# A change to a kernel

A Trainium2 kernel in raw Bass. Each change is traced through the code before it is run; then its result is given, and at the end why.

## The inputs

From the reference program:

~~~python
D_MODEL = 1024
BATCH = 1
SEQ = 256
DEPTH = 2
HEAD_DIM = 64
MIX_WIDTH = D_MODEL
N_HEADS_A = (MIX_WIDTH // 2) // (2 * HEAD_DIM)
DV_A = 2 * HEAD_DIM
N_HEADS_B = (MIX_WIDTH // 2) // HEAD_DIM
DILATED_PATTERNS = ((128, 1), (512, 4), (2048, 16))
N_HEADS_C = (MIX_WIDTH // 2) // HEAD_DIM
MOBA_BLOCK = 256
MOBA_TOPK = 3
MOBA_Q_CHUNK = 16
N_HEADS_D = (MIX_WIDTH // 2) // HEAD_DIM
FORGET_BIAS_INIT = 4.0
Q_BLOCK = 128
NUM_BUCKETS = 32
MAX_DISTANCE = 128
N_BIAS_HEADS = max(N_HEADS_A + N_HEADS_B, N_HEADS_C)
D_FF = -(-8 * D_MODEL // (3 * 256)) * 256
LN_EPS = 1e-5
DEEPNORM_ALPHA = (2 * DEPTH) ** 0.25
DEEPNORM_BETA = (8 * DEPTH) ** -0.25
ATTN_SCALE = HEAD_DIM ** -0.5
AB_SIZES = [N_HEADS_A * 2 * HEAD_DIM, N_HEADS_A * 2 * HEAD_DIM, N_HEADS_A * DV_A,
            N_HEADS_B * HEAD_DIM, N_HEADS_B * HEAD_DIM, N_HEADS_B * HEAD_DIM]
CD_SIZES = [N_HEADS_C * HEAD_DIM] * 3 + [N_HEADS_D * HEAD_DIM] * 3 + [N_HEADS_D]
IN_AB = sum(AB_SIZES)
NA_KH = 8
def setup_inputs(seed=0):
    out = dict(first_inputs(seed))
    for name, value in second_inputs(seed + 1).items():
        if name != "x":
            out[name + "_2"] = value
    return out
def setup_inputs(seed=0):
    import zlib
    import numpy as np
    out = dict(_drawn_inputs(seed))
    spreads = {}
    factors = {'b_ada': 3.955,
     'diff_subln_g': 8.0,
     'forget_b': 32.056,
     'b_ada_2': 2.797,
     'norm_g_2': 8.0,
     'qk_norm_g_2': 8.0,
     'na_rpb_2': 8.0,
     'wa_sink_2': 8.0}
    for name, (base, spread) in spreads.items():
        noise = np.random.default_rng([zlib.crc32(name.encode()), seed]).standard_normal(out[name].shape)
        drawn = base * np.exp(spread * noise) if base else spread * noise
        out[name] = jnp.asarray(drawn.astype(out[name].dtype))
    for name, factor in factors.items():
        out[name] = (out[name] * factor).astype(out[name].dtype)
    return out
~~~

## The kernel

This version passes the check below. Parts that the changes do not touch are left out, as marked.

~~~python
from contextlib import ExitStack
import numpy as np
import concourse.bass as bass
from concourse import mybir
F32 = mybir.dt.float32
F32R = mybir.dt.float32r
ALU = mybir.AluOpType
ACT = mybir.ActivationFunctionType
AX = mybir.AxisListType
P = 128
D = 1024
NT = D // P
T = 256
DFF = 2816
NF = DFF // P
DEPTH = 2
HD = 64
# ... lines 18 to 20 left out
SPLIT = 4
RAW = 4
ALPHA = (2 * DEPTH) ** 0.25
# ... lines 24 to 37 left out
def shape_constants():
# ... lines 39 to 42 left out
    half = np.arange(P) // HD
# ... lines 44 to 86 left out
class Tally:
    def __init__(self, sem, credit=0):
        self.sem, self.total, self.credit = sem, credit, credit
    def take(self, n):
        at = self.total
        self.total += n
        return at
# ... lines 94 to 104 left out
def each(eng, lo, hi, unroll, body, chain=None, links=0):
    for s in range(lo, hi):
        body(At(None, s, 1, 1))
class Chain:
    def __init__(self, eng, sem):
        self.eng, self.sem, self.k, self.reg, self.per = eng, sem, 0, None, 0
# ... lines 111 to 119 left out
    def wait(self, k):
        self.eng.wait_ge(self.sem, self.reg * self.per + k if self.reg is not None else k)
    def link(self, ins):
        self.wait(self.mark(ins))
class Chunk:
    def __init__(self, n, kind, weight, k0, kt, c0, cw, order):
        self.n, self.kind, self.weight = n, kind, weight
        self.k0, self.kt, self.c0, self.cw, self.order = k0, kt, c0, cw, order
        self.pieces = []
class Piece:
    def __init__(self, g, chunk, k0, kt):
        self.g, self.chunk, self.k0, self.kt = g, chunk, k0, kt
class Stage:
    def __init__(self, kind, *, ada=None, bias=None, bias_in=None, chunks=None, diff=None,
                 first=None, gain=None, gain_b=None, gate=None, groups=None, h_wait=None, half=None, hidden=None,
                 hi=None, host=None, items=None, koff=None, ktile=None, last_ln=None, layer=None, hosted=None,
# ... lines 136 to 142 stand in the diff
        self.hi, self.host, self.items, self.koff, self.ktile = hi, host, items, koff, ktile
        self.last_ln, self.layer, self.hosted, self.mm, self.n = last_ln, layer, hosted, mm, n
        self.name, self.nblk, self.need, self.normed, self.o_wait, self.out = name, nblk, need, normed, o_wait, out
        self.pairs, self.q_in, self.qoff, self.qtile, self.ready = pairs, q_in, qoff, qtile, ready
        self.rmm, self.ro, self.root, self.rows, self.sums, self.scale = rmm, ro, root, rows, sums, scale
# ... lines 148 to 154 stand in the diff
class Item:
    def __init__(self, what, chunk, grp, host, n):
        self.what, self.chunk, self.grp, self.host, self.n = what, chunk, grp, host, n
class Rows:
    def __init__(self, chunks, host, grp):
        self.chunks, self.host, self.grp = chunks, host, grp
class Half:
    def __init__(self, n, p, qt, nb, q, k, qoff, koff, vblk, vcol, vw, vrow, bias, sink, diff, out):
        self.n, self.p, self.qt, self.nb, self.q, self.k = n, p, qt, nb, q, k
        self.qoff, self.koff, self.vblk, self.vcol, self.vw, self.vrow = qoff, koff, vblk, vcol, vw, vrow
# ... lines 165 to 167 left out
class Step:
    def __init__(self, g, u, host, gg, ug, more=None):
        self.g, self.u, self.host, self.gg, self.ug, self.more = g, u, host, gg, ug, more
# ... lines 171 to 174 left out
def _build(nc, ctx, a, c, out):
    def sem(name):
        return ctx.enter_context(nc.semaphore(name))
    def sb(name, shape, dt=F32):
        return ctx.enter_context(nc.sbuf_tensor(name, shape, dt))
    X = sb("X", [P, NT, 2 * T])
# ... lines 181 to 185 left out
    T1 = sb("tmp1", [P, 2, 2 * T])
    T2 = sb("tmp2", [P, 2, 2 * T])
    RB = sb("rstd", [P, 2 * T])
    ident = sb("ident", [P, P])
    ones = sb("ones", [P, P])
    head_sum = sb("head_sum", [P, 32])
    rotate = sb("rotate", [P, P])
    SILU_C = sb("silu_c", [P, 24])
    C_COLS = sb("c_cols", [P, 24])
    B1 = sb("b_ada_cols", [P, 2, 48])
    B2 = sb("b_ada2_cols", [P, 2, 72])
    G_COLS = sb("gain_cols", [P, 112])
    E_COLS = sb("head_gain_cols", [P, 9])
    AD = [sb("ada0", [P, 48, 1]), sb("ada1", [P, 48, 1]), sb("ada2", [P, 72, 2]), sb("ada3", [P, 72, 2])]
    GS = sb("gain_scale", [P, NT, 2])
    ACC = sb("ada_partial", [P, 2, 2, AW])
    EPS = sb("eps", [P, 2])
    SINK = sb("sink", [P, 16])
    LAM = sb("lam", [P, 8])
    FB = sb("forget_bias", [8, 1])
    FH = sb("forget_hi", [P, KC, 8], F32R)
    FL = sb("forget_lo", [P, KC, 8], F32R)
    NSINK = sb("neg_sink", [P, 16])
    MX = sb("min_part", [P, 4])
    NM = sb("neg_max", [P, 4])
    ZERO = sb("zero_bias", [P, 1])
# ... lines 212 to 217 stand in the diff
        size = 4 * int(np.prod(shape[1:]))
        if at is None:
            at = used["at"]
            used["at"] = at + (size + 31) // 32 * 32
        return nc.alloc_sbuf_tensor_at(name, shape, dt, offset=at)
    AH = region("hidden_hi", [P, NF, 2 * T], F32R)
    AL = region("hidden_lo", [P, NF, 2 * T], F32R)
    used["at"] = base
# ... lines 226 to 231 left out
    o_at = used["at"]
# ... lines 233 to 239 left out
    assert used["at"] <= nc.sbuf_usable_end and base + 2 * NF * 2 * T * 4 <= nc.sbuf_usable_end
    used["at"] = base
    XIN = region("x_rows", [P, 2, D])
    ROWS = [region(f"rows{k}", [n, P]) for k, n in enumerate((120, 72, 72, 112, 9))]
# ... lines 244 to 256 left out
    SQUARES = [T1[:, 0, :], T1[:, 1, :], T2[:, 0, :], T2[:, 1, :]]
# ... lines 258 to 265 left out
    BANK = [ctx.enter_context(nc.psum_tensor(f"bank{b}", [P, 512], F32)) for b in range(8)]
    PAIR = [(BANK[0], BANK[1]), (BANK[2], BANK[3])]
    B_T, B_STAT, B_ADA = (BANK[4], BANK[5]), BANK[6], BANK[7]
# ... lines 269 to 275 left out
    piece_used = Tally(sem("piece_used"), SPLIT)
    ada_used, ada_sum, ada_out = sem("ada_used"), sem("ada_sum"), sem("ada_out")
    ev_act, ev_dve = Tally(sem("evac_act"), 2), Tally(sem("evac_dve"), 2)
    const_in, rows_in, setup_mm = sem("const_in"), sem("rows_in"), sem("setup_mm")
    tokens_in = sem("tokens_in")
    cond_in, ctx_in, ctx_mm, ctx_done = sem("cond_in"), sem("ctx_in"), sem("ctx_turned"), sem("ctx_done")
    TURN_BANKS = (3, 4, 5, 6)
    setup_act, t5_rows, region_free = sem("x_turned"), sem("t5_rows_ready"), sem("lambda_done")
    skew_out, skew_src, na_out = sem("skew_out"), sem("skew_src"), sem("na_out")
    silu_done, cols_done = sem("silu_done"), sem("cols_done")
    lam_sum, lam_exp = sem("lambda_sums"), sem("lambda_exp")
# ... lines 287 to 295 stand in the diff
    fg_x, fg_abs, fg_exp = sem("forget_logit"), sem("forget_abs"), sem("forget_exp")
    fg_cum, fg_sel = sem("forget_cum"), sem("forget_select")
    fg_in, fg_hi, fg_lo, fg_mm = sem("forget_in"), sem("forget_hi_done"), sem("forget_lo_done"), sem("forget_logits")
    qn_sq, qn_sums, qn_root = Tally(sem("qknorm_sq")), Tally(sem("qknorm_sums")), Tally(sem("qknorm_root"))
    qn_rstd, qn_mm, qn_read = Tally(sem("qknorm_rstd")), Tally(sem("qknorm_mm")), Tally(sem("qknorm_read"), 2)
    spread_in = sem("spread_in")
    scores, nmax = Tally(sem("scores")), Tally(sem("neg_max_ready"))
    exp_done, sink_done = Tally(sem("exp_done"), 4), Tally(sem("sink_exp_done"))
    scaled, probs = Tally(sem("row_scale_ready")), Tally(sem("probs_ready"))
    second = Tally(sem("second_map_scaled"))
    turned, copied = Tally(sem("probs_turned")), Tally(sem("turned_copied"), 2)
    pv_done, o_done = Tally(sem("pv_done")), Tally(sem("o_done"), 2)
# ... lines 308 to 310 left out
    credited = [piece_used, ev_act, ev_dve, h_ready, act32, stat_mm, act_ready,
                 exp_done, copied, o_done, qn_read]
    CHUNKS, PIECES, GROUPS, ADA = [], [], [], []
    W = {"ada": [a["w_ada"][0], a["w_ada"][1], a["w_ada_2"][0], a["w_ada_2"][1]]}
# ... lines 315 to 317 left out
    def chunk(kind, w, k0, kt, c0, cw=CW, order=None):
        ch = Chunk(len(CHUNKS), kind, w, k0, kt, c0, cw, order)
# ... lines 320 to 341 left out
        ch = chunk("a", view(W["ada"][m]), AK * (k % AG), AK, AW * (k // AG), AW, order=(m, k // AG))
# ... lines 343 to 361 left out
        return QB[:, t, :] if t < 8 else KB[:, t - 8, :]
    def place(t):
        r = [r for r in range(4) if t in ROUNDS[r]][0]
        return r, ROUNDS[r].index(t)
    def item_tiles(it):
        kind = it.what[0]
        return [12] if kind == "kv" else [(0 if kind == "q" else 8) + it.what[1] + j for j in range(2)] \
# ... lines 369 to 375 stand in the diff
        add("ada", chunks=[ada_chunk() for _ in range(n)], hosted=len(ADA))
    def need(ada, last):
        n = sum(ADA_CHUNKS[:ada]) + D // CW * (last + 1)
        assert n <= len(ADA), (n, len(ADA))
        return n // AG
    def mod(kind, ada, shift, scale, n, gain=None, gain_b=None, last_ln=False):
        s = add(kind, ada=ada, shift=shift, scale=scale, n=n, gain=gain, gain_b=gain_b, last_ln=last_ln,
                need=None if last_ln else need(ada, max(shift, scale)))
        if kind != "mod":
            s.x = x_ready.total
            s.stat_in, s.stat = stat_in.take(8), stat_mm.take(8)
            s.rstd = rstd_sq.take(1)
            if kind == "rms":
                s.quarters, s.spread, s.copied = rstd_in.take(1), rstd_mm.take(4), rstd_cp.take(2)
            if kind == "ln":
                s.mean, s.cen = mean_mm.take(1), centred.take(8)
        if kind == "ln":
            s.x_out = x_ready.take(1)
        if not last_ln:
            s.src = mod_src.take(8) if kind != "mod" else None
            s.hi, s.h = mod_hi.take(8), h_ready.take(8)
            s.xn = x_norm.take(8) if kind == "ln" else None
    def ffn(w_in, w_out, n, ada, gate, half, hosted, first, bare=(), twice=()):
        steps, host = [], hosted
        for s in range(NF // 2):
            g = chunk("g", view(w_in), 0, KC, CW * s)
            a1 = ada_chunk() if host and s not in bare and len(ADA) < sum(ADA_CHUNKS) else None
            u = chunk("g", view(w_in), 0, KC, DFF + CW * s)
            more = ada_chunk() if s in twice else None
            steps.append(Step(g=g, u=u, host=a1, gg=group("act"), ug=group("dve"), more=more))
        done = len(ADA) if steps[-1].host is None and host else None
        add("ffn_in", hosted=done, n=n, steps=steps, silu=silu_g.take(11), a32=act32.take(11), hi=act_hi.take(11),
            ready=act_ready.take(11), host=host)
        groups = []
        for m in range(4):
            cs = [chunk("g", view(w_out), k, min(KC, NF - k), CW * m) for k in range(0, NF, KC)]
            groups.append(Rows(chunks=cs, host=ada_chunk() if steps[-1].host and m < 3 else None,
# ... lines 413 to 426 stand in the diff
        for c0, what in items:
            if what[0] == "forget":
                st.items.append(Item(what=what, chunk=None, grp=None, host=None, n=n))
            else:
                ch = chunk("g", view(w), 0, KC, c0)
                host = ada_chunk() if len(st.items) < hosted else None
                st.items.append(Item(what=what, chunk=ch, grp=group("act"), host=host,
                                     n=q_n if what[0] == "q" else n))
        st.done = ev_act.total
        if layer >= 2:
            st.sq, st.sums, st.root, st.rstd = qn_sq.take(13), qn_sums.take(13), qn_root.take(4), qn_rstd.take(4)
            st.rows = {t: q_n if t < 8 else n for t in range(13)}
            st.mm, st.take = {}, {}
            for at in sorted(QK_AT):
                for what in QK_AT[at]:
                    if what[0] in ("spread", "rope", "dup"):
                        st.mm[what], st.take[what] = qn_mm.take(1), qn_read.take(1)
            st.bias_in = bias_in.total + 16 * 34
        st.hosted = len(ADA)
        state.update(q_in=st.done, normed=None, hosted=st.hosted)
    def heads(qtile, ktile, vcol, out, bias, sink=None, diff=False, nblk=lambda qt: 4, qoff=0, koff=0, vblk=0,
              vrow=640, vw=P):
        return [Half(n=0, p=p, qt=qt, nb=nblk(qt), q=qtile(p), k=ktile(p), qoff=qoff, koff=koff, vblk=vblk,
                     vcol=vcol(p), vw=vw, vrow=vrow, bias=bias and (lambda hh, p=p, qt=qt: bias(p, hh, qt)),
                     sink=None if sink is None else sink(p), diff=diff, out=out(p))
                for p in range(4) for qt in range(2)]
    def attention(halves, sub=None):
        s = add("attn", halves=halves, sub=sub, **state)
        s.bias_in = bias_in.total
# ... lines 456 to 472 left out
    def causal_heads(q, k, vcol, out_tile, bias, diff=False):
# ... lines 474 to 506 left out
    for l in range(DEPTH):
        last = l == DEPTH - 1
# ... lines 509 to 518 left out
        halves = heads(lambda p: p, lambda p: p, lambda p: P * p, lambda p: p,
# ... lines 520 to 522 left out
        if not last:
            one = dict(nblk=lambda qt: 2, qoff=T, koff=T, vblk=2, bias=None)
# ... lines 525 to 542 left out
        ch = p.chunk
# ... lines 544 to 548 left out
    def ahead(at, f, split, late):
        p = f(at.u)
        if p.g + SPLIT >= len(PIECES):
            return
        if PIECES[p.g + SPLIT].chunk.n - p.chunk.n > RAW:
            late.append(p.g + SPLIT)
        else:
            split(at, lambda s: PIECES[f(s).g + SPLIT])
    def wait_slot(eng, at, f):
        if f(at.u).n < RAW:
            return
        before = lambda s: CHUNKS[f(s).n - RAW]
        if before(at.u).kind == "g":
            wait_split(eng, at, lambda s: before(s).pieces[-2])
            if at.reg is not None:
                eng.sem_inc(sp_waited, 1)
            wait_split(eng, at, lambda s: before(s).pieces[-1])
        else:
            eng.wait_ge(ada_used, at(lambda s: before(s).raw_order + 1))
# ... lines 568 to 577 left out
    def _(sp):
# ... lines 579 to 597 left out
        def bias(s, part, parts):
# ... lines 599 to 611 left out
            else:
                tiles, row = [], NA_ROWS * NA_WIDTH
                for q in range(4):
                    half, qt = q % 2, q // 2
# ... lines 616 to 625 left out
            for dst, src in tiles[len(tiles) * part // parts:len(tiles) * (part + 1) // parts]:
                sp.dma_start(dst, src).then_inc(bias_in.sem, 16)
        for s, after in zip(PLAN, PLAN[1:] + [None]):
# ... lines 629 to 652 left out
    def _(pool):
        chain = Chain(pool, pool_chain)
# ... lines 655 to 681 left out
        def ffn_in(s):
            def step(at):
                t = at(lambda k: 2 * k)
                pool.wait_ge(act_hi.sem, at(lambda k: s.hi + k + 1))
                pool.tensor_tensor(AL[:, bass.ds(t, 2), 0:s.n], T2[:, :, 0:s.n],
                                   AH[:, bass.ds(t, 2), 0:s.n].bitcast(F32), ALU.subtract
                                   ).then_inc(act_ready.sem, 1)
# ... lines 689 to 712 left out
    def _(pe):
        closed, one = {"at": 0}, At(None, 0, 1, 1)
        def mm(o, w, x, start, stop):
            return pe.matmul(o, w, x, start=start, stop=stop, skip_group_check=True)
# ... lines 717 to 720 left out
        def ada(at, f):
            close(f(at.u).raw_order)
# ... lines 723 to 737 left out
        def wait_bank(at, f):
            g = f(at.u)
            if g.n >= 2:
                before = lambda s: GROUPS[f(s).n - 2]
                pe.wait_ge(before(at.u).tally.sem, at(lambda s: before(s).done))
        def features(at, f, grp, kt_all, k_base, xh, xl, n, width=2, left=None, ready=None, hook=None):
            ch = f(at.u)
            for i, pc in enumerate(ch.pieces):
                wait_split(pe, at, lambda s: f(s).pieces[i])
# ... lines 747 to 772 left out
        def modulated(last):
            return lambda kk: pe.wait_ge(h_ready.sem, last - NT + kk + 1)
        def qk_norm(s, i, j):
            for what in QK_AT.get((i, j), ()):
# ... lines 777 to 785 left out
                elif kind in ("spread", "rope", "dup"):
                    pe.wait_ge(qn_read.sem, s.take[what] - 1)
# ... lines 788 to 794 left out
                    elif kind == "rope":
                        pe.wait_ge(qn_read.sem, s.take["spread", t] + 1)
                        ins = mm(o[:, 0:T], rotate[:, :], qk_tile(t)[:, 0:T], True, True)
                    else:
                        pe.wait_ge(qn_read.sem, s.take["rope", 12] + 1)
                        ins = mm(o[:, :], dup[t][:, :], KB[:, 4, :], True, True)
                    ins.then_inc(qn_mm.sem, 1)
        def qkv(s):
            for i, it in enumerate(s.items):
                ch, grp = it.chunk, it.grp
                ready = modulated(s.ready) if it is s.items[0] else None
# ... lines 806 to 813 left out
                wait_bank(one, lambda _: grp)
                pair = PAIR[grp.n % 2]
# ... lines 816 to 841 left out
        def proj(s, norm):
            xh, xl, kt = (AH, AL, NF) if s.hidden else (HH, HL, NT)
            if not s.hidden:
                pe.wait_ge(o_done.sem, s.ready)
            def hidden(kk):
                if kk % 2 == 0:
                    pe.wait_ge(act_ready.sem, s.ready - NF // 2 + kk // 2 + 1)
            def two(at):
                for b in range(2):
                    grp = lambda k: s.groups[2 * k + b]
                    wait_bank(at, lambda k: grp(k).grp)
                    for j in range(len(grp(0).chunks)):
                        features(at, lambda k: grp(k).chunks[j], grp(at.u).grp, kt, KC * j, xh, xl, s.n,
                                 ready=hidden if s.hidden and at.u == 0 and b == 0 else None)
# ... lines 856 to 863 left out
        def setup():
# ... lines 865 to 874 left out
            mm(BANK[2][0:N_T5, 0:BIAS_L], TABLE[:, :], ONEHOT[:, :], True, True).then_inc(setup_mm, 1)
        def turn_tokens():
            pe.wait_ge(tokens_in, 16)
            for k, b in enumerate(TURN_BANKS):
# ... lines 879 to 883 left out
        def context():
            pe.wait_ge(ctx_in, 32)
            for f in range(NT):
                for q in range(2):
                    ins = pe.transpose(BANK[f // 2][:, T * (f % 2) + P * q:T * (f % 2) + P * q + P],
                                       X[:, 4 * q + f // 2, T + P * (f % 2):T + P * (f % 2) + P], ident[:, :])
            ins.then_inc(ctx_mm, 1)
        def sums(s, m, done=None):
            for t in (2 * m, 2 * m + 1):
# ... lines 893 to 898 stand in the diff
                elif s.kind == "rms":
                    squares(s, t, B_STAT)
        def squares(s, t, bank):
            pe.wait_ge(stat_in.sem, s.stat_in + t + 1)
# ... lines 903 to 913 stand in the diff
            for q in range(4):
                mm(BANK[q][:, 0:w], ones[32 * q:32 * q + 1, :], RB[32 * q:32 * q + 1, 0:w], True, True
                   ).then_inc(rstd_mm.sem, 1)
        def busy(n):
# ... lines 918 to 940 stand in the diff
                for _ in range(n if h.nb < 4 and h.vrow == D and not after_sub else 0):
                    mm(B_T[h.cp % 2][:, 0:P], ident[:, :], ones[:, :], True, True)
            def score(h):
                nk, at = P * h.nb, h.qoff + P * h.qt
                forget = h in FORGET
                if h is FORGET[0]:
# ... lines 947 to 950 left out
                for hh in range(2):
                    half = slice(HD * hh, HD * hh + HD)
                    ins = mm(o[hh][:, 0:nk], QB[half, h.q, at:at + P], KB[half, h.k, h.koff:h.koff + nk], True,
# ... lines 954 to 956 left out
                if forget:
                    sel = [NEGSEL[hh][:, 2 * h.p + hh, :] for hh in range(2)]
                    for hh in range(2):
                        mm(o[hh][:, 0:nk], sel[hh], NCUM[hh][:, 0:nk], False, False)
                    for b in range(h.nb):
                        for hh in range(2):
                            ins = mm(o[hh][:, P * b:P * b + P], CUM[hh][:, P * h.qt:P * h.qt + P], sel[hh], False,
# ... lines 964 to 966 left out
            def turn(h):
                for k in range(h.slots):
                    bank = B_T[h.cp % 2 if k == 0 else (h.cp + 1) % 2]
# ... lines 970 to 978 left out
            def values(h, pair):
                vb = VB[:, 0:4 * 640 if h.vrow == 640 else 2 * h.vrow].rearrange("p (b n) -> p b n", n=h.vrow)
                pe.wait_ge(copied.sem, h.cp + h.slots)
                if h.qt == 0:
                    pe.wait_ge(o_done.sem, h.o - 1)
# ... lines 984 to 992 left out
            def sub_sums():
                for j in range(2):
                    pe.wait_ge(sub_sq, j + 1)
                    pe.wait_ge(copied.sem, s.sub_cp + j - 1)
                    mm(B_T[(s.sub_cp + j) % 2][:, :], ones[:, :], T1[:, j, :], True, True).then_inc(sub_mm, 1)
# ... lines 998 to 1014 left out
        def finish(s):
            pe.wait_ge(x_ready.sem, s.x)
# ... lines 1017 to 1021 left out
        for before, s, after in zip([None] + PLAN, PLAN, PLAN[1:] + [None]):
# ... lines 1023 to 1043 left out
    def _(act):
        chain = Chain(act, act_chain)
        late = list(range(SPLIT))
        one = At(None, 0, 1, 1)
        def split(at, f):
# ... lines 1049 to 1058 left out
        def used(at, f):
            act.wait_ge(piece_used.sem, at(lambda s: f(s).g + SPLIT + 1))
        def rows(dst, src):
            act.dma_start(dst, src).then_inc(rows_in, 16)
        def setup():
# ... lines 1064 to 1085 left out
            for k, b in enumerate(TURN_BANKS):
                act.wait_ge(setup_mm, 4 + k)
                act.activation(X[:, 2 * k:2 * k + 2, 0:T], BANK[b][:, :].rearrange("p (t n) -> p t n", t=2),
                               ACT.Copy).then_inc(setup_act, 1)
        def lambdas():
            act.wait_ge(lam_sum, 1)
            act.activation(LAM[:, 2:4], LAM[:, 0:2], ACT.Exp).then_inc(lam_exp, 1)
            act.wait_ge(fg_in, 16)
            act.activation(FH[:, :, :], FRAW[:, :, :], ACT.Copy).then_inc(fg_hi, 1)
        def context():
            act.wait_ge(ctx_mm, 1)
            for b in range(4):
                act.activation(X[:, 2 * b:2 * b + 2, T:2 * T], BANK[b][:, :].rearrange("p (t n) -> p t n", t=2),
# ... lines 1099 to 1114 stand in the diff
            act.wait_ge(stat_mm.sem, s.stat + NT)
            bank, eps = (B_T[0], EPS[:, 0:1]) if s.kind == "ln" else (B_STAT, EPS[:, 1:2])
            w = s.n if s.kind == "ln" else s.n // 4
            act.activation(RB[:, 0:w], bank[:, 0:w], ACT.Sqrt, bias=eps, scale=1.0 / D).then_inc(rstd_sq.sem, 1)
            if s.kind == "rms":
                act.wait_ge(rstd_mm.sem, s.spread + 4)
                for q in (2, 3):
                    act.activation(RB[:, w * q:w * q + w], BANK[q][:, 0:w], ACT.Copy).then_inc(rstd_cp.sem, 1)
        def modulate(s):
            act.wait_ge(ada_out, s.need)
            ad = AD[s.ada]
            for t in range(NT):
                src = NORM_TILE[t % 4] if s.kind == "rms" else NORM_HALF[t % 4]
                if s.kind != "mod":
                    act.wait_ge(mod_src.sem, s.src + t + 1)
                for v in range(s.n // T):
                    cols, sh = slice(v * T, v * T + T), ad[:, 8 * s.shift + t, v:v + 1]
                    if s.kind == "rms":
                        ins = act.activation(HH[:, t, cols], src[:, cols], ACT.Identity, bias=sh)
                    elif s.kind == "ln":
                        ins = act.activation(HH[:, t, cols], src[:, cols], ACT.Identity, bias=GS[:, t, 1:2],
                                             scale=GS[:, t, 0:1])
                    else:
                        ins = act.activation(HH[:, t, cols], X[:, t, cols], ACT.Identity, bias=sh,
                                             scale=ad[:, 8 * s.scale + t, v:v + 1])
# ... lines 1140 to 1144 left out
            if s.kind == "ln":
                act.wait_ge(x_norm.sem, s.xn + NT)
        def qk_squares(s, it):
            pair = PAIR[it.grp.n % 2]
            for j, t in enumerate(item_tiles(it)):
# ... lines 1150 to 1152 left out
                act.activation(SQUARES[k][:, 0:w], pair[j][:, 0:w], ACT.Square).then_inc(qn_sq.sem, 1)
        def qk_roots(s, i, j):
            for kind, r in QK_AT.get((i, j), ()):
                if kind == "sums":
                    rows = slice(0, 32 * len(ROUNDS[r]))
                    act.wait_ge(qn_sums.sem, s.sums + ROUND_END[r])
                    if r:
                        act.wait_ge(qn_mm.sem, s.mm["spread", ROUNDS[r - 1][-1]] + 1)
                    act.activation(RB[rows, :], B_STAT[rows, :], ACT.Sqrt, bias=EPS[rows, 1:2], scale=1.0 / HD
                                   ).then_inc(qn_root.sem, 1)
        def qkv(s):
            if s.layer == 0:
                act.wait_ge(skew_out, 48)
            for i, it in enumerate(s.items):
                if it.what[0] == "forget":
                    forget_logs()
                    continue
                for j, p in enumerate(it.chunk.pieces):
# ... lines 1171 to 1176 stand in the diff
                    dst, t = (QB if kind == "q" else KB), it.what[1]
                    for j in range(2):
                        ins = act.activation(dst[:, t + j, 0:n], pair[j][:, 0:n], ACT.Copy,
                                             scale=-SCALE if s.first and kind == "q" else 1.0)
                elif kind == "v":
                    row = D if s.first else 640
                    v = VB[:, 0:n // P * row].rearrange("p (b n) -> p b n", n=row)
                    for j in range(n // T):
                        ins = act.activation(v[:, 2 * j:2 * j + 2, it.what[1]:it.what[1] + CW],
                                             pair[j][:, :].rearrange("p (b n) -> p b n", b=2), ACT.Copy)
                else:
                    v = VB[:, :].rearrange("p (b n) -> p b n", n=640)
                    act.activation(KB[:, 4, :], pair[0][:, :], ACT.Copy)
                    ins = act.activation(v[:, :, 512:640], pair[1][:, :].rearrange("p (b n) -> p b n", b=4),
                                         ACT.Copy)
                if s.layer >= 2:
                    qk_squares(s, it)
# ... lines 1194 to 1196 left out
        def ffn_in(s):
            n = s.n
            def hidden_hi(at):
                t = at(lambda k: 2 * k)
                wait_apart(act, act32.sem, at(lambda k: s.a32 + k + 1), act_waited)
                act.activation(AH[:, bass.ds(t, 2), 0:n], T2[:, :, 0:n], ACT.Copy).then_inc(act_hi.sem, 1)
            def step(at):
                gg = s.steps[at.u].gg
                for i in range(KC // PIECE):
                    ahead(at, lambda k: s.steps[k].g.pieces[i], split, late)
                used(at, lambda k: s.steps[k].g.pieces[-1])
                act.wait_ge(act32.sem, at(lambda k: s.a32 + k))
                act.activation(T1[:, 0, 0:n], PAIR[gg.n % 2][0][:, 0:n], ACT.Silu)
                act.activation(T1[:, 1, 0:n], PAIR[gg.n % 2][1][:, 0:n], ACT.Silu).then_inc(silu_g.sem, 1)
                act.wait_ge(silu_g.sem, at(lambda k: s.silu + k + 1))
                act.sem_inc(ev_act.sem, 1)
                for i in range(KC // PIECE):
                    ahead(at, lambda k: s.steps[k].u.pieces[i], split, late)
                hidden_hi(at)
            each(act, 0, 10, unroll(s), step)
# ... lines 1217 to 1222 stand in the diff
                    if m and ch is g.chunks[0]:
                        squares(norm, m - 1, s.groups[m - 1].grp.done)
        def forget_logs():
            act.wait_ge(fg_mm, 1)
            act.activation(FD, B_STAT[0:8, 0:T], ACT.Identity, bias=FB[:, 0:1]).then_inc(fg_x, 1)
            act.wait_ge(fg_abs, 1)
            chain.link(act.activation(FD_ABS, FD_ABS, ACT.Exp, scale=-1.0))
            act.activation(FD_ABS, FD_ABS, ACT.Ln, bias=1.0).then_inc(fg_exp, 1)
        def attn(s):
            hs = s.halves
            def exp(h):
                first = 2 * (h.n % 2)
                act.wait_ge(nmax.sem, h.mx + 1)
                if h.sink is not None:
                    act.wait_ge(nmax.sem, h.mx + 2)
                if h.n >= 2:
                    before = hs[h.n - 2]
                    act.wait_ge(turned.sem, before.tu + before.slots)
                for hh in range(2) if h.sink is not None else ():
                    act.activation(ES[:, first + hh:first + hh + 1], SINK[:, h.sink + hh:h.sink + hh + 1], ACT.Exp,
                                   bias=NM[:, first + hh:first + hh + 1]).then_inc(sink_done.sem, 1)
                for hh in range(2):
                    j, nk = first + hh, P * h.nb
                    act.wait_ge(nmax.sem, h.mx + hh + 1)
                    act.activation(PR[:, j, 0:nk], BANK[j][:, 0:nk], ACT.Exp, bias=NM[:, j:j + 1], scale=-1.0,
                                   accum_out=RS[:, j:j + 1]).then_inc(exp_done.sem, 1)
            def copy(h):
                for k in range(h.slots):
# ... lines 1251 to 1256 left out
                    bank = B_T[(h.cp + k) % 2]
                    act.activation(PT[:, slot % 4, 0:nb, :], bank[:, 0:P * nb].rearrange("p (b n) -> p b n", n=P),
                                   ACT.Copy).then_inc(copied.sem, 1)
            def sub_squares():
                for j in range(2):
                    act.wait_ge(o_done.sem, hs[4 * j + 3].o + 1)
# ... lines 1263 to 1281 left out
        for before, s, after in zip([None] + PLAN, PLAN, PLAN[1:] + [None]):
# ... lines 1283 to 1306 left out
    def _(dve):
        chain = Chain(dve, dve_chain)
        late = list(range(SPLIT))
        closed = {"read": 0, "acc": [0, 0]}
        one = At(None, 0, 1, 1)
        def split(at, f):
# ... lines 1313 to 1317 left out
        def used(at, f):
            dve.wait_ge(piece_used.sem, at(lambda s: f(s).g + SPLIT + 1))
        def ada(at, f, part=0, parts=1):
            ch = f(at.u)
            g, first = ch.raw_order // AG, ch.raw_order % AG * AK
            if part == 0:
                if first and g > closed["read"]:
                    close(ch.raw_order)
                wait_landed(dve, at, f)
                if first == 0 and g >= 2:
                    dve.wait_ge(ada_sum, g - 1)
            w, nv = raw_ap(ch.n, AK, AW), vectors(ch)
            for k in range(AK * part // parts, AK * (part + 1) // parts):
                for v in range(nv):
                    acc = ACC[:, g % 2, v, :]
                    i = first + k if ch.order[0] < 2 else 8 + 2 * (first + k) + v
                    if first + k == 0:
                        ins = dve.tensor_scalar(acc, w[:, k, :], SILU_C[:, i:i + 1], None, ALU.mult)
                    else:
                        chain.wait(closed["acc"][v])
                        ins = dve.scalar_tensor_tensor(out=acc, in0=w[:, k, :], scalar=SILU_C[:, i:i + 1], in1=acc,
                                                       op0=ALU.mult, op1=ALU.add)
                    closed["acc"][v] = chain.mark(ins)
            if part == parts - 1:
                chain.wait(closed["acc"][nv - 1])
                dve.sem_inc(ada_used, 1)
        def ahead_of(at, f, host=None, hook=None):
            n = len(f(at.u).pieces)
            for i in range(n):
                ahead(at, lambda k: f(k).pieces[i], split, late)
                if host:
                    ada(at, host, i, n)
                if hook:
                    hook(i)
# ... lines 1352 to 1378 left out
        def parameters():
# ... lines 1380 to 1395 left out
            dve.scalar_tensor_tensor(out=T5ROW[:, :], in0=BANK[2][0:N_T5, 0:BIAS_L], scalar=-1.0, in1=T5MASK[:, :],
                                     op0=ALU.mult, op1=ALU.add).then_inc(t5_rows, 1)
            dve.wait_ge(t5_rows, 1)
        def lambdas():
            pairs = LROW[:, :, :].rearrange("p (a b) d -> p a b d", b=2)
            chain.link(dve.tensor_tensor(LPROD[:, :, :], pairs[:, :, 0, :], pairs[:, :, 1, :], ALU.mult))
            dve.tensor_reduce(LAM[:, 0:2], LPROD[:, :, :], AX.X, ALU.add).then_inc(lam_sum, 1)
# ... lines 1403 to 1410 left out
        def norm(s):
            n, ad = s.n, AD[s.ada]
            rms = s.kind == "rms"
# ... lines 1414 to 1423 left out
            if s.kind == "ln":
                dve.wait_ge(mean_mm.sem, s.mean + 1)
                for t in range(NT):
                    dve.scalar_tensor_tensor(out=X[:, t, 0:n], in0=B_STAT[:, 0:n], scalar=-1.0 / D, in1=X[:, t, 0:n],
                                             op0=ALU.mult, op1=ALU.add).then_inc(centred.sem, 1)
                dve.wait_ge(centred.sem, s.cen + NT)
# ... lines 1430 to 1442 left out
            def scaled_tile(t):
                if rms:
                    if t >= 4:
                        dve.wait_ge(h_ready.sem, s.h + t - 3)
                    for v in range(n // T):
                        cols = slice(v * T, v * T + T)
# ... lines 1449 to 1465 left out
            def low_tile(t):
                if rms:
                    dve.wait_ge(mod_hi.sem, s.hi + t + 1)
                    for v in range(n // T):
                        cols = slice(v * T, v * T + T)
# ... lines 1471 to 1486 left out
            for t in range(NT + 1):
                if t < NT:
                    scaled_tile(t)
                if t and not s.last_ln:
                    low_tile(t - 1)
            if s.kind == "ln" and not s.last_ln:
                dve.wait_ge(x_norm.sem, s.xn + NT)
            if s.kind == "ln":
                dve.drain().then_inc(x_ready.sem, 1)
        def ffn_in(s):
            n = s.n
            def step(at):
                ahead_of(at, lambda k: s.steps[k].g, (lambda k: s.steps[k].host) if s.steps[at.u].host else None)
                ahead_of(at, lambda k: s.steps[k].u, (lambda k: s.steps[k].more) if s.steps[at.u].more else None)
                used(at, lambda k: s.steps[k].u.pieces[-1])
                dve.wait_ge(silu_g.sem, at(lambda k: s.silu + k + 1))
                dve.wait_ge(act_ready.sem, at(lambda k: s.ready + k))
                pair = PAIR[s.steps[at.u].ug.n % 2]
                for j in range(2):
                    ins = dve.tensor_tensor(T2[:, j, 0:n], T1[:, j, 0:n], pair[j][:, 0:n], ALU.mult)
                ins.then_inc(act32.sem, 1)
                dve.wait_ge(act32.sem, at(lambda k: s.a32 + k + 1))
                dve.sem_inc(ev_dve.sem, 1)
            each(dve, 0, 11, 2, step)
            if s.hosted:
                close(s.hosted)
        def proj(s):
# ... lines 1514 to 1544 stand in the diff
            dve.wait_ge(sub_rt, 1)
            for j in range(2):
                o, r = OF[:, 2 * j:2 * j + 2, :], T2[:, j, :].rearrange("p (t n) -> p t n", t=2)
                chain.link(dve.reciprocal(r, r))
                chain.link(dve.scalar_tensor_tensor(out=o, in0=o, scalar=E_COLS[:, 0:1], in1=r, op0=ALU.mult,
                                                    op1=ALU.mult))
                chain.link(dve.tensor_copy(HH[:, 2 * j:2 * j + 2, 0:T], o))
                chain.link(dve.tensor_tensor(HL[:, 2 * j:2 * j + 2, 0:T], o,
                                             HH[:, 2 * j:2 * j + 2, 0:T].bitcast(F32), ALU.subtract))
        def forget_cum():
            dve.wait_ge(fg_x, 1)
            dve.scalar_tensor_tensor(out=FD_ABS, in0=FD, scalar=-1.0, in1=FD, op0=ALU.mult, op1=ALU.max
# ... lines 1557 to 1560 left out
            chain.link(dve.drain())
            chain.link(dve.tensor_tensor(FD_MIN, FD_MIN, FD_ABS, ALU.subtract))
            dve.tensor_tensor_scan(CUM[0], FD_ONE.rearrange("p a b -> p (a b)"), FD_MIN, 0.0, ALU.mult, ALU.add
                                   ).then_inc(fg_cum, 1)
            dve.wait_ge(fg_cum, 1)
            dve.tensor_scalar(NCUM[0], CUM[0], -1.0, None, ALU.mult).then_inc(fg_cum, 1)
        def qk_norm(s, i, j):
            for what in QK_AT.get((i, j), ()):
                kind, t = what
# ... lines 1570 to 1573 left out
                elif kind == "neighbour":
                    dve.wait_ge(bias_in.sem, s.bias_in)
# ... lines 1576 to 1579 left out
                elif kind != "sums":
                    o = B_T[s.take[what] % 2]
                    dve.wait_ge(qn_mm.sem, s.mm[what] + 1)
# ... lines 1583 to 1595 left out
        def attn(s):
            dve.wait_ge(bias_in.sem, s.bias_in)
            hs = s.halves
            def maxima(h):
# ... lines 1600 to 1616 left out
                for hh in range(2) if h.bias else ():
                    j, w = first + hh, min(nk, T)
                    if free:
                        chain.wait(marks[hh])
# ... lines 1621 to 1642 left out
            def join(h):
                first, nk = 2 * (h.n % 2), P * h.nb
                dve.wait_ge(second.sem, h.second + 1)
                dve.scalar_tensor_tensor(out=PR[:, first, 0:nk], in0=PR[:, first, 0:nk], scalar=RI[:, first:first + 1],
                                         in1=PR[:, first + 1, 0:nk], op0=ALU.mult, op1=ALU.add).then_inc(probs.sem, 1)
            def take(h, pair):
                o = B_O[pair % 2][:, 0:T]
                dve.wait_ge(pv_done.sem, h.pv + 1)
                if h.diff:
                    dve.tensor_copy(OF[:, h.out, :], o).then_inc(o_done.sem, 1)
                else:
                    hi, lo = HH[:, h.out, h.qoff:h.qoff + T], HL[:, h.out, h.qoff:h.qoff + T]
                    chain.link(dve.tensor_copy(hi, o))
                    dve.tensor_tensor(lo, o, hi.bitcast(F32), ALU.subtract).then_inc(o_done.sem, 1)
# ... lines 1657 to 1725 left out
~~~

## The check

Each version is built for the chip and then run in the instruction-level simulator with its race detector on. The run must end, and the outputs must be finite and agree with the reference within bounds. A version can fail by a data race, a semaphore race, a deadlock, NaN or inf, wrong values, a read of memory that it has not written, or a refusal by the build. The simulator fills memory that was never written with NaN and refuses most reads of bytes that still belong to an earlier tile.

## Change 1, to the kernel above

~~~diff
--- before.py
+++ after.py
@@ -136,7 +136,8 @@
                  mm=None, n=None, name=None, nblk=None, need=None, normed=None, o_wait=None, out=None, pairs=None,
                  q_in=None, qoff=None, qtile=None, ready=None, rmm=None, ro=None, root=None, rows=None, sums=None, scale=None,
                  shift=None, silu=None, sink=None, sq=None, steps=None, take=None, unroll=None, vblk=None,
-                 vcol=None, vrow=None, vw=None, what=None, x=None, x_out=None, a32=None, halves=None, sub=None):
+                 vcol=None, vrow=None, vw=None, what=None, x=None, x_out=None, a32=None, halves=None, sub=None,
+                 tile6=None):
         self.kind, self.ada, self.bias, self.bias_in = kind, ada, bias, bias_in
         self.chunks, self.diff, self.first, self.gain, self.gain_b = chunks, diff, first, gain, gain_b
         self.gate, self.groups, self.h_wait, self.half, self.hidden = gate, groups, h_wait, half, hidden
@@ -148,7 +149,7 @@
         self.shift, self.silu, self.sink, self.sq, self.steps = shift, silu, sink, sq, steps
         self.take, self.unroll, self.vblk, self.vcol, self.vrow = take, unroll, vblk, vcol, vrow
         self.vw, self.what, self.x, self.x_out, self.a32 = vw, what, x, x_out, a32
-        self.halves, self.sub = halves, sub
+        self.halves, self.sub, self.tile6 = halves, sub, tile6
 class Group:
     def __init__(self, n, tally, done):
         self.n, self.tally, self.done = n, tally, done
@@ -212,6 +213,7 @@
     RS = sb("row_sum", [P, 4])
     ES = sb("sink_exp", [P, 4])
     RI = sb("row_scale", [P, 4])
+    ROOT1, EXP1 = sb("root_unread", [P, 1]), sb("exp_unread", [P, 1])
     base = (nc.sbuf_base + 63) // 64 * 64
     used = {"at": base}
     def region(name, shape, dt=F32, at=None):
@@ -287,9 +289,10 @@
     h_ready = Tally(sem("h_ready"), 2)
     mod_src, mod_hi, x_norm = Tally(sem("mod_src")), Tally(sem("mod_hi")), Tally(sem("x_normed"))
     centred = Tally(sem("centred"))
-    stat_in, stat_mm = Tally(sem("stat_in")), Tally(sem("stat_mm"), 2)
+    stat_in, stat_mm = Tally(sem("stat_in")), Tally(sem("stat_mm"), 4)
     rstd_in, rstd_mm, rstd_cp = Tally(sem("rstd_quarters")), Tally(sem("rstd_spread")), Tally(sem("rstd_copied"))
     rstd_sq, mean_mm, x_ready = Tally(sem("rstd_sqrt")), Tally(sem("mean_mm")), Tally(sem("x_ready"))
+    x_tile = Tally(sem("x_tile6"))
     silu_g, act32, act_hi = Tally(sem("silu_g")), Tally(sem("act32"), 1), Tally(sem("act_hi"))
     act_ready = Tally(sem("act_ready"), 1)
     bias_in = Tally(sem("bias_in"))
@@ -369,7 +372,7 @@
             if kind in "qk" else []
     def add(kind, **k):
         now = dict(h_wait=h_ready.total, o_wait=o_done.total, x=x_ready.total,
-                   bias_in=bias_in.total, last_ln=False)
+                   bias_in=bias_in.total, last_ln=False, tile6=x_tile.total)
         PLAN.append(Stage(kind, **{**now, **k}))
         return PLAN[-1]
     def ada_run(n):
@@ -413,14 +416,14 @@
                                grp=group("dve")))
         add("proj", hosted=len(ADA) if bare else None, n=n, groups=groups, ada=ada, gate=gate, half=half, hidden=True,
             first=first,
-            ready=act_ready.total, x_out=x_ready.take(1),
+            ready=act_ready.total, x_out=x_ready.take(1), tile6=x_tile.take(1),
             need=need(ada, gate))
     def w_out(w, n, ada, gate, first, hosted):
         groups = [Rows(chunks=[chunk("g", view(w), 0, KC, CW * m)], host=ada_chunk() if m < hosted else None,
                        grp=group("dve")) for m in range(4)]
         all_hosted = len(ADA) if ada in (0, 3) else None
         add("proj", hosted=all_hosted, n=n, groups=groups, ada=ada, gate=gate, half=False, hidden=False, first=first,
-            ready=o_done.total, x_out=x_ready.take(1),
+            ready=o_done.total, x_out=x_ready.take(1), tile6=x_tile.take(1),
             need=need(ada, gate))
     def qkv(w, items, n, hosted, q_n, layer):
         st = add("qkv", n=n, items=[], ready=h_ready.total, first=n == T, layer=layer)
@@ -893,6 +896,10 @@
                 if s.kind == "ln":
                     if done:
                         pe.wait_ge(ev_dve.sem, done)
+                    elif t == 6:
+                        pe.wait_ge(x_tile.sem, s.tile6)
+                    elif t == 7:
+                        pe.wait_ge(x_ready.sem, s.x)
                     ins = mm(B_STAT[:, 0:s.n], ones[:, :], X[:, t, 0:s.n], t == 0, t == NT - 1)
                     if t == NT - 1:
                         ins.then_inc(mean_mm.sem, 1)
@@ -903,11 +910,11 @@
             if s.kind == "rms":
                 w = s.n // 4
                 for q in range(4):
-                    ins = mm(bank[32 * q:32 * q + 32, 0:w], ones[:, 0:32], T1[:, t % 2, w * q:w * q + w], t == 0,
+                    ins = mm(bank[32 * q:32 * q + 32, 0:w], ones[:, 0:32], SQUARES[t % 4][:, w * q:w * q + w], t == 0,
                              t == NT - 1)
                 ins.then_inc(stat_mm.sem, 1)
             else:
-                mm(bank[:, 0:s.n], ones[:, :], T1[:, t % 2, 0:s.n], t == 0, t == NT - 1).then_inc(stat_mm.sem, 1)
+                mm(bank[:, 0:s.n], ones[:, :], SQUARES[t % 4][:, 0:s.n], t == 0, t == NT - 1).then_inc(stat_mm.sem, 1)
         def spread_rstd(s):
             pe.wait_ge(rstd_in.sem, s.quarters + 1)
             w = s.n // 4
@@ -918,23 +925,23 @@
             for _ in range(n):
                 mm(B_T[1][:, 0:P], ident[:, :], ones[:, :], True, True)
         def stats(s, before):
-            busy(6 if s.kind == "rms" else 4)
-            pe.wait_ge(x_ready.sem, s.x)
+            busy(4 if s.kind == "rms" else 3)
+            if before.kind != "proj":
+                pe.wait_ge(x_ready.sem, s.x)
             for m in range(3 if before.kind == "proj" else 0, 4):
                 sums(s, m)
             if s.kind == "ln":
                 busy(4)
                 for t in range(NT):
                     squares(s, t, B_T[0])
-                    busy(1)
             if s.last_ln:
                 context()
             if s.kind == "rms":
-                busy(10)
+                busy(6)
                 spread_rstd(s)
-                busy(18)
+                busy(13)
             else:
-                busy(20)
+                busy(14)
         def attn(s):
             def busy(h, n):
                 after_sub = s.sub and h.n in (s.sub[1] + 1, s.sub[1] + 2)
@@ -1099,16 +1106,20 @@
                                ACT.Copy).then_inc(ctx_done, 1)
             act.wait_ge(ctx_done, 4)
         def square(s, t):
-            act.wait_ge(stat_mm.sem, s.stat + t - 1)
-            act.activation(T1[:, t % 2, 0:s.n], X[:, t, 0:s.n], ACT.Square).then_inc(stat_in.sem, 1)
+            act.wait_ge(stat_mm.sem, s.stat + t - 3)
+            act.activation(SQUARES[t % 4][:, 0:s.n], X[:, t, 0:s.n], ACT.Square).then_inc(stat_in.sem, 1)
         def squares(s, m, done):
             if s.kind == "rms":
                 act.wait_ge(ev_dve.sem, done)
                 for t in (2 * m, 2 * m + 1):
                     square(s, t)
         def stats(s, before):
+            early = s.kind == "rms" and before.kind == "proj"
+            if early:
+                act.wait_ge(x_tile.sem, s.tile6)
+                square(s, 6)
             act.wait_ge(x_ready.sem, s.x)
-            for t in range(6 if s.kind == "rms" and before.kind == "proj" else 0, NT):
+            for t in range(7 if early else 0, NT):
                 if s.kind == "ln":
                     act.wait_ge(centred.sem, s.cen + t + 1)
                 square(s, t)
@@ -1171,6 +1182,8 @@
                     ahead(one, lambda _: p, split, late)
                     if s.layer >= 2:
                         qk_roots(s, i, j)
+                if it is s.items[-1]:
+                    act.activation(EXP1[:, :], ZERO[:, 0:1], ACT.Exp)
                 used(one, lambda _: it.chunk.pieces[-1])
                 pair, kind, n = PAIR[it.grp.n % 2], it.what[0], it.n
                 if kind in "qk":
@@ -1217,6 +1230,8 @@
             step(At(None, 10, 1, 1))
         def proj(s, norm):
             for m, g in enumerate(s.groups):
+                if m == 1:
+                    act.activation(ROOT1[:, :], EPS[:, 0:1], ACT.Sqrt)
                 for ch in g.chunks:
                     for p in ch.pieces:
                         ahead(one, lambda _: p, split, late)
@@ -1514,31 +1529,34 @@
             n, ad = s.n, AD[s.ada]
             dve.wait_ge(ada_out, s.need)
             for m, g in enumerate(s.groups):
+                last = g is s.groups[-1]
                 for ch in g.chunks:
-                    ahead_of(one, lambda _: ch, (lambda _: g.host) if g.host and ch is g.chunks[-1] else None)
-                used(one, lambda _: g.chunks[-1].pieces[-1])
-                pair = PAIR[g.grp.n % 2]
+                    if last and ch is g.chunks[-1]:
+                        for p in ch.pieces[:-1]:
+                            ahead(one, lambda _: p, split, late)
+                    else:
+                        ahead_of(one, lambda _: ch, (lambda _: g.host) if g.host and ch is g.chunks[-1] else None)
                 if m == 0 and s.half:
                     chain.link(dve.tensor_scalar(GS[:, :, 0:n // T], ad[:, 8 * s.gate:8 * s.gate + 8, 0:n // T], 0.5,
                                                  None, ALU.mult))
                 if s.first:
-                    for j in range(2):
-                        t = 2 * m + j
-                        ins = dve.tensor_scalar(T2[:, j, 0:n], pair[j][:, 0:n], ad[:, 8 * s.gate + t, :], None, ALU.mult)
-                    chain.link(ins)
-                    ins = dve.scalar_tensor_tensor(out=X[:, 2 * m:2 * m + 2, 0:n], in0=X[:, 2 * m:2 * m + 2, 0:n],
-                                                   scalar=ALPHA, in1=T2[:, :, 0:n], op0=ALU.mult, op1=ALU.add)
-                else:
-                    for j in range(2):
-                        t = 2 * m + j
-                        for v in range(n // T):
-                            cols = slice(v * T, v * T + T)
-                            gate = GS[:, t, v:v + 1] if s.half else ad[:, 8 * s.gate + t, v:v + 1]
-                            ins = dve.scalar_tensor_tensor(out=X[:, t, cols], in0=pair[j][:, cols], scalar=gate,
-                                                           in1=X[:, t, cols], op0=ALU.mult, op1=ALU.add)
+                    x = X[:, 2 * m:2 * m + 2, 0:n]
+                    chain.link(dve.tensor_scalar(x, x, ALPHA, None, ALU.mult))
+                used(one, lambda _: g.chunks[-1].pieces[-1])
+                pair = PAIR[g.grp.n % 2]
+                for j in range(2):
+                    t = 2 * m + j
+                    for v in range(n // T):
+                        cols = slice(v * T, v * T + T)
+                        gate = GS[:, t, v:v + 1] if s.half else ad[:, 8 * s.gate + t, v:v + 1]
+                        ins = dve.scalar_tensor_tensor(out=X[:, t, cols], in0=pair[j][:, cols], scalar=gate,
+                                                       in1=X[:, t, cols], op0=ALU.mult, op1=ALU.add)
+                    if last and j == 0:
+                        ins.then_inc(x_tile.sem, 1)
                 chain.link(ins)
                 dve.sem_inc(g.grp.tally.sem, 1)
             dve.sem_inc(x_ready.sem, 1)
+            ahead(one, lambda _: s.groups[-1].chunks[-1].pieces[-1], split, late)
             if s.hosted:
                 close(s.hosted)
         def sub_norm():
~~~

### Trace

1. Hunks in order.
- `Stage` gains `tile6`, which is stored.
- SBUF gains `ROOT1` and `EXP1`, both [P, 1].
- The `stat_mm` credit goes from 2 to 4, and semaphore `x_tile` is new.
- `add` defaults `tile6=x_tile.total`; both `add("proj")` calls take one `x_tile`.
- PE `sums` for "ln" waits on `x_tile` at t=6 and `x_ready` at t=7.
- PE `squares` reads `SQUARES[t % 4]` (T1 and T2) in place of T1.
- PE `stats` drops its `x_ready` wait after a proj, and has fewer `busy` matmuls on `B_T[1]`.
- ACT `square` writes `SQUARES[t % 4]` with the wait moved from t-1 to t-3; tile 6 is squared early for rms after proj.
- ACT adds an Exp into `EXP1` in qkv and a Sqrt into `ROOT1` in proj.
- DVE `proj` scales X by ALPHA in place, no longer uses T2, increments `x_tile`, and defers the last `ahead`.

2. Does the new credit agree with the new wait? The first norm has `s.stat` = 4. At t=0 the wait is 4+0-3 = 1, already met by a credit of 4. At t=4 it is 5, which is the matmul of tile 0, the former occupant of slot 0. At t=7 it is 8, the matmul of tile 3, slot 3. The next norm has `s.stat` = 12; t=0 waits for 9, the previous tile 4, in slot 0. The final `s.stat + NT` is 12, all eight matmuls. `stat_mm` is in `credited`; the code that applies credits is left out, but the list holds tallies carrying their own `credit`. The arithmetic fits.

3. Could squares now in T2 overwrite something still read? Four users are visible.
- `ffn_in` on Pool reads T2 for `AL`, incrementing `act_ready`. In the following proj, ACT `squares` first does `act.wait_ge(ev_dve.sem, done)` for group 0. DVE frees that group after PE used its last piece, and PE in `hidden` waited for `s.ready - NF // 2 + kk // 2 + 1`; at kk=20 this is `s.ready`, all eleven Pool subtractions. The Pool read therefore precedes.
- `sub_norm` uses T2 as `r` on DVE, ahead of proj in DVE order and chain-linked, so `ev_dve` covers it.
- The old `s.first` proj wrote T2 as a temporary; the diff removes exactly that.
- In "ln", `square` waits for `centred`, which DVE issues after the proj, hence after everything above.
The last "ln" before an rms ends in `dve.drain().then_inc(x_ready.sem, 1)`, and rms squares with no proj before them wait for `x_ready`. `NORM_TILE` and `NORM_HALF` are defined in left-out lines. If they alias T1 and T2, norm writes still come after the root, which waits for all eight stat matmuls.

4. Is `x_tile` counted correctly? The first proj takes 0 and leaves the total at 1; the next norm's `add` reads `tile6` = 1. DVE increments once per proj, at `last and j == 0`, on the final v instruction of that tile. With m=3 and j=0, t = 6. For j=1 `ins` is rebound before `chain.link(ins)`, so no instruction gets two increments. Only DVE increments, in order. An "ln" after the first proj waits ≥ 1 at t=6 and ≥ `s.x` at t=7, and `x_ready` comes after the linked write of tile 7. Earlier tiles take the `done` branch. Reading tile 6 while DVE writes tile 7 touches disjoint bytes.

5. What did the removed PE `x_ready` wait protect? It preceded B_STAT work and, later, writes to BANK[0..3] in `spread_rstd` and `context`, banks which proj's DVE reads. For rms, `squares` of tile 7 waits for `stat_in`, incremented by ACT only after `act.wait_ge(x_ready.sem, s.x)`. `spread_rstd` follows `rstd_in`, itself downstream of the root over all tiles. For "ln", t=7 waits for `x_ready` directly, before `context`. The leading `busy` already stood before the wait and targets `B_T[1]`. Removing `busy(1)` between squares removes no wait. No access to the four banks becomes unordered.

6. Early tile 6 on ACT: it waits for `x_tile`, then `stat_mm` ≥ `s.stat` + 3, which is tile 2's matmul. PE does that pair inside proj before `stats`; ACT had produced tiles 0 to 5 by m=3. Tile 7 needs tile 3, likewise earlier. PE does not need tile 6 to finish the last group, so no cycle forms.

7. The ALPHA scaling now precedes `used`. Could another engine still be reading `X[:, 0:2]` at m=0? ACT's "mod" reads X and feeds `h_ready`. For w_out, DVE has passed attention's `pv_done`, downstream of qkv and its `h_ready` waits. For the FFN, DVE's eleven `ffn_in` steps waited for `piece_used`, and PE features use modulated operands. X is thus no longer read. At m=1 PE sums read tiles 0 and 1 only while DVE scales 2 and 3. The scale is linked before the fused multiply-add reads it.

8. Operand values: the old first branch gave X·ALPHA + pair·gate, and the new one gives the same up to rounding. `gate` picks GS when `s.half`; the old first branch ignored half. `w_out` passes half=False; the FFN calls are left out, so a first FFN with half set cannot be excluded, but no printed line shows one. For n = T, v runs once over the width-1 AD tile. The fused instruction has one PSUM tensor input and SBUF others, the form the other branch ran; the Trainium skill allows VectorE at most one PSUM tensor input.

9. The last chunk skips `ahead_of`, hence any host. In `ffn`, hosts exist for m < 3 only. In `w_out` they exist for `m < hosted`; a value of 4 would leave an ada chunk unsummed and `ada_used` short. The calls are left out, so this remains open without evidence for the fault.

10. Does deferring the final `ahead` deadlock? It splits piece g+4, into the slot of piece g. DVE's `used` waits for PE to finish g, and g itself was split at g-4, before. PE wants g+4 only in a later stage, after `x_ready`, and SP's refill of the raw slot serves chunks later still. The order of DVE's splits and of `late` is unchanged. The wait is moved, not inverted.

11. Added ACT instructions: `ROOT1` and `EXP1` are never read. EPS is already a bias of ACT's root, so it is written. `ZERO` is allocated earlier; its memset and its ordering with ACT are left out. By the last qkv item ACT has waited on several engines. Successive writes to either scratch are on ACT, with waits such as `silu_g` or `stat_mm` between. Both need only a few bytes per partition; the total cannot be formed from the printed lines.

12. Weighing: no printed line yields a fault. Residual doubts are a host in the last w_out group, half with first, and the initialisation of `ZERO`. The riskiest new access is the T2 square while Pool may still read T2; `act.wait_ge(ev_dve.sem, done)`, with PE's wait on `act_ready`, closes it. The forecast is that the version ends with correct values.

Verdict before the run: it passes the check (chance of passing: 82 in 100).

### Result

The version deadlocked.

~~~text
DeadlockException: Deadlock detected!
simulate(): machine quiescent with 21 timeline(s) still parked — deadlock:
  core 0 I-1251: parked on SemWait { wait: SyncWait { sync_type: semaphore, id: 147, ant_name: Some("act_hi"), wait_mode: sem_ge_imm, wait_value: Some(1), wait_reg: None }, receive_overhead_ns: 35 }
  core 0 I-185: parked on SemWait { wait: SyncWait { sync_type: semaphore, id: 108, ant_name: Some("ada_used"), wait_mode: sem_ge_imm, wait_value: Some(20), wait_reg: None }, receive_overhead_ns: 0 }
  core 0 I-18762: parked on SemWait { wait: SyncWait { sync_type: semaphore, id: 135, ant_name: Some("centred"), wait_mode: sem_ge_imm, wait_value: Some(1), wait_reg: None }, receive_overhead_ns: 4 }
  core 0 I-24293: parked on SemWait { wait: SyncWait { sync_type: semaphore, id: 109, ant_name: Some("ada_sum"), wait_mode: sem_ge_imm, wait_value: Some(10), wait_reg: None }, receive_overhead_ns: 7 }
[cut]
~~~

## Trying a fix

Step 9 found this: the wait for `ada_used` 20 is for ADA chunk 19, likely hosted by the last `w_out` group. The new branch skips its accumulation, so that count and `ada_sum` 10 stay short. The waits for `centred` 1 and `act_hi` 1 likely follow. Only the final split needs deferring.

~~~diff
--- before.py
+++ after.py
@@ -1533,6 +1533,9 @@
                 for ch in g.chunks:
                     if last and ch is g.chunks[-1]:
-                        for p in ch.pieces[:-1]:
-                            ahead(one, lambda _: p, split, late)
+                        for i, p in enumerate(ch.pieces):
+                            if p is not ch.pieces[-1]:
+                                ahead(one, lambda _: p, split, late)
+                            if g.host:
+                                ada(one, lambda _: g.host, i, len(ch.pieces))
                     else:
                         ahead_of(one, lambda _: ch, (lambda _: g.host) if g.host and ch is g.chunks[-1] else None)
~~~

Every part of the last group's host is again accumulated before `used`, in the former order, so `ada_used` can reach 20 and the sum can follow. Only the split of the piece four ahead stays deferred, and the host's data does not depend on it. No space or credit changes. The left-out setup of `ZERO`, the enlarged use of T2, and `half` together with `first` could still hide a second fault behind the deadlock. Chance of passing: 84 in 100.

The patched version passed the check.

The run confirms that restoring the host's work ends the deadlock, and with it step 9's doubt; the patched version was not run on a chip. The patch cures the fault: the skipped partial sums are computed again, and the deferred last split stays. It gives up nothing of the change beyond the skipped work. That the last `w_out` group has a host, marked likely in the try, rested on left-out calls. The pass bears it out: the patch changes nothing unless `g.host` is set in the last group, and `ffn` gives hosts for m < 3 only.

## Why change 1 failed

The deciding rule comes from the code: every hosted chunk owes one `ada_used`, made inside `ada` by `dve.sem_inc(ada_used, 1)` at `part == parts - 1`. Before the change the call of `ahead_of` with `g.host` paid it on each group's last chunk, the fourth group's included. The Trainium skill's page Debugging Trainium Hangs lists an unsatisfiable semaphore wait as a cause of hangs, so a chip would hang too (not run).

The trace in hindsight. Step 9 found the right place, that the last chunk "skips `ahead_of`, hence any host", but left it "open without evidence for the fault". The printed code gave evidence: `host=ada_chunk() if m < hosted else None` can cover all four m, and the removed line ran `g.host` on every group's last chunk. The old code handled a host there and the new code silently cannot. The values of `hosted` are left out, so certainty was not available, but a dropped obligation deserved more than a residual doubt.

Step 10 holds for the deferred `ahead`, but its deadlock question stopped there: it never counted `ada_used`, on which `wait_slot` depends. Step 12 repeated the dismissal with "no printed line yields a fault". Step 3 counts four visible users of T2 but passes over `qk_squares`, which writes `SQUARES[k]`, and `SQUARES` includes T2; the run showed no fault from this gap. The other two doubts, `half` with `first` and the initialisation of `ZERO`, are untouched by the repair, and the patched version passed.

To carry over. When a special case for the last trip replaces a helper call, list every argument the old call carried and every semaphore increment made inside it, and count those increments against the waits that need them.
